# A change to a kernel

A Trainium2 kernel in raw Bass. Each change is traced through the code before it is run; then its result is given, and at the end why.

## The inputs

From the reference program:

~~~python
D_MODEL = 1024
BATCH = 1
SEQ = 256
DEPTH = 1
A_HEADS = 8
A_HEAD_DIM = 64
A_WIDTH = A_HEADS * A_HEAD_DIM
MOBA_BLOCK = 256
MOBA_TOPK = 3
MOBA_Q_CHUNK = 32
REL_BUCKETS = 32
REL_MAX_DIST = 128
B_HEADS = 8
B_HEAD_DIM = 64
B_WIDTH = B_HEADS * B_HEAD_DIM
DECAY_LORA = 64
AAA_LORA = 64
GATE_LORA = 160
GN_EPS = 64e-5
COL_A = 3 * A_WIDTH
COL_B = 3 * B_WIDTH + DECAY_LORA + AAA_LORA + GATE_LORA
COL_G = 2 * D_MODEL
TOTAL_IN = COL_A + COL_B + COL_G
PEER_HEADS = 8
PEER_NKEYS = 128
PEER_EXPERTS = PEER_NKEYS * PEER_NKEYS
PEER_TOPK = 16
PEER_QDIM = 256
PEER_HALF = PEER_QDIM // 2
PEER_CHUNK = 128
RMS_EPS = 1e-6
NEG = -1e30
kernel_name = 'moba_rwkv7_peer_hybrid'
_drawn_inputs = setup_inputs
def setup_inputs(seed: int = 0) -> dict:
    key = jax.random.key(seed)
    ks = jax.random.split(key, 26)
    f32 = jnp.float32
    L = DEPTH
    def nrm(k, shape, scale):
        return jax.random.normal(k, shape, f32) * scale
    ratio = jnp.arange(B_WIDTH, dtype=f32) / (B_WIDTH - 1)
    return {
        'x': nrm(ks[0], (BATCH, SEQ, D_MODEL), 1.0),
        'norm1_g': 1.0 + nrm(ks[1], (L, D_MODEL), 0.02),
        'w_in': nrm(ks[2], (L, D_MODEL, TOTAL_IN), D_MODEL ** -0.5),
        'rwkv_mu': jax.random.uniform(ks[3], (L, COL_B), f32),
        'w0': (-6.5 + 5.0 * ratio ** 0.85)[None, :] + nrm(ks[4], (L, B_WIDTH), 0.1),
        'w_lora_up': nrm(ks[5], (L, DECAY_LORA, B_WIDTH), 0.1),
        'a0': nrm(ks[6], (L, B_WIDTH), 0.1),
        'a_lora_up': nrm(ks[7], (L, AAA_LORA, B_WIDTH), AAA_LORA ** -0.5),
        'g_lora_up': nrm(ks[8], (L, GATE_LORA, B_WIDTH), GATE_LORA ** -0.5),
        'k_k': 0.85 + nrm(ks[9], (L, B_WIDTH), 0.05),
        'k_a': 1.0 + nrm(ks[10], (L, B_WIDTH), 0.05),
        'r_k': nrm(ks[11], (L, B_HEADS, B_HEAD_DIM), 0.1),
        'lnx_g': 1.0 + nrm(ks[12], (L, B_WIDTH), 0.02),
        'lnx_b': nrm(ks[13], (L, B_WIDTH), 0.02),
        'w_proj_a': nrm(ks[14], (L, A_WIDTH, D_MODEL), A_WIDTH ** -0.5),
        'w_proj_b': nrm(ks[15], (L, B_WIDTH, D_MODEL), B_WIDTH ** -0.5),
        'w_out': nrm(ks[16], (L, D_MODEL, D_MODEL), D_MODEL ** -0.5),
        'norm2_g': 1.0 + nrm(ks[17], (L, D_MODEL), 0.02),
        'peer_wq': nrm(ks[18], (L, D_MODEL, PEER_HEADS * PEER_QDIM), D_MODEL ** -0.5),
        'peer_subkeys': nrm(ks[19], (L, PEER_HEADS, 2, PEER_NKEYS, PEER_HALF), PEER_HALF ** -0.5),
        'peer_u': nrm(ks[20], (L, PEER_EXPERTS, D_MODEL), D_MODEL ** -0.5),
        'peer_v': nrm(ks[21], (L, PEER_EXPERTS, D_MODEL), 0.5),
        'rel_bias': nrm(ks[22], (A_HEADS, REL_BUCKETS), 0.5),
        'normf_g': 1.0 + nrm(ks[23], (D_MODEL,), 0.02),
    }
def setup_inputs(seed=0):
    import zlib
    import numpy as np
    out = dict(_drawn_inputs(seed))
    spreads = {}
    factors = {'lnx_g': 2.976, 'lnx_b': 2.873, 'normf_g': 2.902}
    for name, (base, spread) in spreads.items():
        noise = np.random.default_rng([zlib.crc32(name.encode()), seed]).standard_normal(out[name].shape)
        drawn = base * np.exp(spread * noise) if base else spread * noise
        out[name] = jnp.asarray(drawn.astype(out[name].dtype))
    for name, factor in factors.items():
        out[name] = (out[name] * factor).astype(out[name].dtype)
    return out
~~~

## The kernel

This version passes the check below. Parts that the changes do not touch are left out, as marked.

~~~python
import math
from contextlib import ExitStack
import concourse.bass as bass
from concourse import mybir
F32 = mybir.dt.float32
F32R = mybir.dt.float32r
BF16 = mybir.dt.bfloat16
U32 = mybir.dt.uint32
ALU = mybir.AluOpType
ACT = mybir.ActivationFunctionType
AX_X = mybir.AxisListType.X
P = 128
T = 256
NT = T // P
D = 1024
KT = D // P
HEADS = 8
HD = 64
W = HEADS * HD
CT = W // P
LORA = 64
GLORA = 160
NB_IN = 28
NB_GATE = 16
NKEYS = 128
TOPK = 16
RMS_EPS = 1e-6
GN_EPS = 64e-5
NEG = -1e30
LOWEST = -3.0e38
RAW = 4
HALF = NKEYS // 2
V_N1, V_N2, V_NF = 0, 8, 16
V_W0, V_A0, V_KK, V_KA, V_RK, V_LG, V_LB = 24, 28, 32, 36, 40, 44, 48
V_MU = 52
NMIX = 15
NVEC = V_MU + NMIX
C_ID, C_ONE, C_BLK, C_IOTA, C_M4, C_NM1, C_NM1T, C_LV = 0, 128, 256, 384, 512, 1024, 1152, 1280
LEVELS = [2, 4, 8, 16, 32, 64]
NCONST = C_LV + 128 * len(LEVELS)
def block_program(nc, x, w_in, w_proj, w_out, w_q, u_t, v_t, vecs, lora_wa, lora_g, rel_bias_t, bucket_onehot,
                  consts, subkeys_t, out):
    with ExitStack() as ctx:
        def sb(name, shape, dt=F32):
            return ctx.enter_context(nc.sbuf_tensor(name, shape, dt))
        def sem(name):
            return ctx.enter_context(nc.semaphore(name))
        arena_at = -(-nc.sbuf_base // 32) * 32
        arena = sb("arena", [P, P * T])
        xT = sb("xT", [P, KT, T])
        xh = sb("xh", [P, KT, T], F32R)
        xl = sb("xl", [P, KT, T], F32R)
        raw_at = -(-nc.sbuf_base // 32) * 32
        raw = sb("raw", [P, RAW, D])
        lo = nc.alloc_sbuf_tensor_at("lo", [P, RAW, D], F32R, offset=raw_at)
        hi = sb("hi", [P, RAW, D], F32R)
        con = sb("con", [P, NCONST])
        vec = sb("vec", [P, NVEC])
        i1T = sb("i1T", [P, T])
        i2T = sb("i2T", [P, T])
        gT = sb("gT", [P, T])
        oh1 = sb("oh1", [P, 2, 4, P])
        oh2 = sb("oh2", [P, 2, 4, P])
        small = sb("small", [P, 64])
        PS = ctx.enter_context(nc.psum_tensor("PS", [P, 8, 512], F32))
        bias_dram = nc.dram_tensor("bias_rows", [HEADS, P, 512], F32, kind="Internal").ap()
        ident = con[:, C_ID:C_ID + P]
        ones = con[:, C_ONE:C_ONE + P]
        blk = con[:, C_BLK:C_BLK + P]
        iota = con[:, C_IOTA:C_IOTA + P]
        mask4 = con[:, C_M4:C_M4 + 512]
        zeros = con[:, C_LV:C_LV + 256].bitcast(BF16)
        gh, gl = xh[:, 0:4, :], xl[:, 0:4, :]
        def area(a, n, *shape):
            v = arena[:, a:a + n]
            if len(shape) == 2:
                return v.rearrange("p (a b) -> p a b", b=shape[1])
            if len(shape) == 3:
                return v.rearrange("p (a b c) -> p a b c", b=shape[1], c=shape[2])
            return v
# ... lines 81 to 100 left out
        def slot(n):
            return area(R0 + 1024 * n, 1024, CT, T)
        gB, bonus, bh, kh, vtok = slot(0), slot(1), slot(4), slot(5), area(R0 + 6144, 1024, NT, W)
        KR = area(R0 + 2048, 2048, CT, 2, T)
# ... lines 105 to 108 left out
        E = area(R0 + 12288, CT * 2 * 129, CT, 2, 129)
# ... lines 110 to 113 left out
        X = area(R0 + 16384, 2048, 16, P)
        XT = area(R0 + 18432, 2048, 16, P)
# ... lines 116 to 118 left out
        ST = area(R0 + 24064, 256, CT, HD)
        osb, ocen, osq = area(R0 + 16384, 1024, CT, T), area(R0 + 17408, 1024, CT, T), area(R0 + 18432, 1024, CT, T)
        coef = area(0, P * T, P, T)
        qT = area(16384, 4096, 16, T)
        subk = area(20480, 2048, 16, P)
        S = area(22528, 4096, 2, 16, P)
        tv = area(26624, 512, 2, 256)
        ti = area(27136, 512, 2, 256).bitcast(U32)
        tif = area(27648, 512, 2, 256)
        cand = area(28160, 2048, HEADS, 256)
        eqt = area(30208, 2048, P, TOPK)
        bp = area(32256, 128).bitcast(U32)
        bpa = area(32384, 128).bitcast(U32)
        bpf = area(32512, 128)
        bvs = area(16384, 256, 2, P)
        i1s = area(16640, 256, 2, P)
        i2s = area(16896, 256, 2, P)
        landed = [sem(f"unit_landed{j}") for j in range(RAW)]
        hi_made = sem("hi_made")
        lo_dve = sem("lo_made_by_vector")
        lo_pool = sem("lo_made_by_gpsimd")
        unit_done = sem("unit_multiplied")
        act_evac = sem("act_evacuated")
        dve_evac = sem("dve_evacuated")
        dve_step = sem("dve_step")
        pe_step = sem("pe_step")
# ... lines 145 to 162 left out
        p1_ps, p1_sb, x_ps, x_sb = sem("p1_ps"), sem("p1_sb"), sem("x_ps"), sem("x_sb")
        g_ps, g_sb, sk_ps, sk_sb, st_ps, st_sb = (sem("g_ps"), sem("g_sb"), sem("sk_ps"), sem("sk_sb"), sem("st_ps"),
                                                  sem("st_sb"))
        o_ps, o_sb, mu_ps, cen_sb, var_ps, ob_made = (sem("o_ps"), sem("o_sb"), sem("mu_ps"), sem("cen_sb"),
                                                      sem("var_ps"), sem("ob_made"))
        y_made, h_made = sem("y_made"), sem("h_made")
        subk_in, score_ps, score_sb = sem("subk_in"), sem("score_ps"), sem("score_sb")
        shift_made, exp_made, picks_made, picks_ps, picks_sb = (sem("shift_made"), sem("exp_made"), sem("picks_made"),
                                                                sem("picks_ps"), sem("picks_sb"))
        hot_made, hot_ps, hot_dve, hot_act = sem("hot_made"), sem("hot_ps"), sem("hot_dve"), sem("hot_act")
        ge_made, coef_made, acc_open = sem("gelu_made"), sem("coef_made"), sem("acc_open")
        gh_made, gl_made, acc_done = sem("gh_made"), sem("gl_made"), sem("acc_done")
        zero_made = sem("zero_made")
        fin_ps, fin_sb, stored = sem("fin_ps"), sem("fin_sb"), sem("stored")
        U_IN, U_PROJ, U_OUT, U_Q, U_U, U_V = 0, 44, 52, 60, 76, 204
        U_END = 332
        block = ctx.enter_context(nc.Block())
        @block.sync
        def _(sp):
            def load(src, j):
                sp.dma_start(raw[:, j, :], src).then_inc(landed[j], 16)
            sp.dma_start(xin, x.rearrange("(n p) d -> p n d", p=P)).then_inc(x_in, 16)
            sp.dma_start(con[:], consts).then_inc(const_in, 16)
            sp.dma_start(vec[:], vecs).then_inc(const_in, 16)
            for j in range(RAW):
                load(w_in[j], j)
            with sp.Fori(1, U_PROJ // 4) as i:
                for j in range(RAW):
                    sp.wait_ge(unit_done, 4 * i + (j - 3))
                    load(w_in[4 * i + j], j)
            for dst, src in ((lwa, lora_wa), (lg0, lora_g[0:P]), (lg1[0:GLORA - P], lora_g[P:GLORA]),
                             (bonehot[0:33], bucket_onehot), (relb[0:32, 0:8], rel_bias_t)):
                sp.dma_start(dst, src).then_inc(lora_in, 16)
            for g in range(U_PROJ, U_OUT):
                sp.wait_ge(unit_done, g - 3)
                load(w_proj[g - U_PROJ], g % 4)
                if g == U_PROJ + 1:
                    sp.wait_ge(rows_sb, 1)
                    sp.dma_start(bias_dram, rowsb[0:HEADS, :].unsqueeze(1).to_broadcast([HEADS, P, 512])
                                 ).then_inc(rows_out, 16)
                    sp.wait_ge(rows_out, 16)
                    for qt, k0, nk in ((0, 0, P), (1, P, T)):
                        src = bass.AP(bias_dram.tensor, T - 1 - qt * P, [[511, P], [512 * P, HEADS], [1, nk]])
                        sp.dma_start(biasT[:, :, k0:k0 + nk], src).then_inc(bias_in, 16)
            for g in range(U_OUT, U_Q):
                sp.wait_ge(unit_done, g - 3)
                load(w_out[g - U_OUT], g % 4)
            with sp.Fori(0, 4) as i:
                for j in range(RAW):
                    sp.wait_ge(unit_done, 4 * i + (U_Q + j - 3))
                    load(w_q[4 * i + j], j)
            for j in range(RAW):
                sp.wait_ge(unit_done, U_U + j - 3)
                load(u_t[j], j)
            sp.wait_ge(h_made, 8)
            sp.dma_start(subk, subkeys_t).then_inc(subk_in, 16)
            with sp.Fori(1, 32) as i:
                for j in range(RAW):
                    sp.wait_ge(unit_done, 4 * i + (U_U + j - 3))
                    load(u_t[4 * i + j], j)
            for j in range(RAW):
                sp.wait_ge(unit_done, U_V + j - 3)
                load(v_t[j], j)
            with sp.Fori(1, 32) as i:
                for j in range(RAW):
                    sp.wait_ge(unit_done, 4 * i + (U_V + j - 3))
                    load(v_t[4 * i + j], j)
            for n in range(4):
                sp.wait_ge(fin_sb, n + 1)
                sp.dma_start(out.rearrange("(n p) d -> n p d", p=P)[n // 2, :, 512 * (n % 2):512 * (n % 2) + 512],
                             xin[:, n // 2, 512 * (n % 2):512 * (n % 2) + 512]).then_inc(stored, 16)
            sp.wait_ge(stored, 64)
        @block.tensor
        def _(pe):
            mm = nc.tensor.matmul
            def splits_ready(g, lo_sem, lo_count):
                pe.wait_ge(hi_made, g + 1)
                pe.wait_ge(lo_sem, lo_count)
            def product(ps, s, mh, ml, k0=0, k1=KT):
                for k in range(k0, k1):
                    c = slice(P * k, P * k + P)
                    mm(ps, hi[:, s, c], mh[:, k, :], start=(k == k0), stop=False)
                    mm(ps, hi[:, s, c], ml[:, k, :], start=False, stop=False)
                    last = mm(ps, lo[:, s, c], mh[:, k, :], start=False, stop=(k == k1 - 1))
                return last
            def sum_of_squares(n):
                pe.wait_ge(sq_made, n + 1)
                for k in range(KT):
                    last = mm(PS[:, 2, 0:T], ones, sq[:, k, :], start=(k == 0), stop=(k == KT - 1))
                last.then_inc(ss_made, 1)
# ... lines 253 to 263 left out
            with pe.Fori(0, U_PROJ // 4) as i:
                for j in range(4):
                    splits_ready(4 * i + j, lo_dve, 4 * i + (j + 1))
                    pe.wait_ge(act_evac, 4 * i + (j + 1))
                    product(PS[:, j % 2, 0:T], j, xh, xl).then_inc(unit_done, 1)
            evacs = U_PROJ
            pe.wait_ge(lora_in, 80)
            pe.wait_ge(dve_step, REL_ROW)
            mm(PS[0:8, 2, :], relb[0:33, 0:8], bonehot[0:33, :], start=True, stop=True).then_inc(rows_ps, 1)
            pe.wait_ge(act_evac, 2 + evacs)
            for n in range(NT):
                for c in range(CT):
# ... lines 276 to 305 left out
            for c in range(CT):
# ... lines 307 to 314 left out
                mm(PS[:, 5, 0:T], lg0[:, col], mix[:, 13, :], start=True, stop=False)
                mm(PS[:, 5, 0:T], lg1[0:32, col], mix[0:32, 14, :], start=False, stop=True).then_inc(lor_ps, 1)
            pe.wait_ge(kk_sq, 1)
            pe.wait_ge(oa_made, 2)
# ... lines 319 to 418 left out
            for g in range(U_PROJ, U_OUT):
                splits_ready(g, lo_pool, g - U_PROJ + 1)
                if g >= U_PROJ + 2:
                    pe.wait_ge(dve_evac, g - U_PROJ - 1)
                product(PS[:, g % 2, 0:T], g % 4, oh, ol, 0, 4)
                product(PS[:, g % 2, T:2 * T], g % 4, oh, ol, 4, 8).then_inc(unit_done, 1)
            pe.wait_ge(y_made, 8)
            for g in range(U_OUT, U_Q):
                splits_ready(g, lo_dve, g - 7)
                if g >= U_OUT + 2:
                    pe.wait_ge(h_made, g - U_OUT - 1)
                product(PS[:, g % 2, 0:T], g % 4, xh, xl).then_inc(unit_done, 1)
            sum_of_squares(1)
            pe.wait_ge(xn_made, 2)
            with pe.Fori(0, 4) as i:
                for j in range(4):
                    splits_ready(4 * i + (U_Q + j), lo_dve, 4 * i + (U_Q + j - 7))
                    pe.wait_ge(act_evac, 4 * i + (evacs + j + 1))
                    product(PS[:, j % 2, 0:T], j, xh, xl).then_inc(unit_done, 1)
            evacs += 16
            pe.wait_ge(act_evac, evacs + 2)
            pe.wait_ge(subk_in, 16)
            for m in range(8):
                n, q = m // 4, m % 4
                if m >= 4:
                    pe.wait_ge(score_sb, m - 3)
                for u in range(4 * q, 4 * q + 4):
                    last = mm(PS[:, 4 + m % 4, P * (u % 4):P * (u % 4) + P], qT[:, u, P * n:P * n + P], subk[:, u, :],
                              start=True, stop=True)
                last.then_inc(score_ps, 1)
            with pe.Fori(0, HALF // 4) as i:
                for j in range(4):
                    splits_ready(4 * i + (U_U + j), lo_pool, 4 * i + (8 + j + 1))
                    pe.wait_ge(act_evac, 4 * i + (evacs + j + 1))
                    product(PS[:, j % 2, 0:T], j, xh, xl).then_inc(unit_done, 1)
            evacs += HALF
            pe.wait_ge(picks_made, 1)
            pe.wait_ge(score_sb, 8)
            for b, src in ((2, i1s), (3, i2s), (4, bvs)):
                for n in range(NT):
                    last = nc.tensor.transpose(PS[:, b, P * n:P * n + P], src[:, n, :], ident)
                last.then_inc(picks_ps, 1)
            pe.wait_ge(picks_sb, 3)
            with pe.Fori(0, T // 8) as i:
                for f in range(2):
                    pe.wait_ge(hot_made, 2 * i + (f + 1))
                    pe.wait_ge(hot_dve, 2 * i + (f + 1))
                    pe.wait_ge(hot_act, 2 * i + (f + 1))
                    for k in range(4):
                        mm(PS[:, 5 + f, HALF * k:HALF * k + HALF], oh1[:, f, k, :], oh2[:, f, k, 0:HALF], start=True,
                           stop=True)
                        last = mm(PS[:, 2 + f, HALF * k:HALF * k + HALF], oh1[:, f, k, :], oh2[:, f, k, HALF:],
                                  start=True, stop=True)
                    last.then_inc(hot_ps, 1)
            with pe.Fori(0, HALF // 4) as i:
                for j in range(4):
                    splits_ready(4 * i + (U_U + HALF + j), lo_pool, 4 * i + (8 + HALF + j + 1))
                    pe.wait_ge(act_evac, 4 * i + (evacs + j + 1))
                    product(PS[:, j % 2, 0:T], j, xh, xl).then_inc(unit_done, 1)
            evacs += HALF
            pe.wait_ge(act_evac, evacs + 2)
            pe.wait_ge(zero_made, 1)
            for b in range(4):
                mm(PS[:, b, :], zeros[:, 0:P], zeros, start=True, stop=False, skip_group_check=True)
            with pe.Fori(0, NKEYS // 4) as i:
                for j in range(4):
                    splits_ready(4 * i + (U_V + j), lo_dve, 4 * i + (U_U + j - 7))
                    pe.wait_ge(gh_made, 4 * i + (j + 1))
                    pe.wait_ge(gl_made, 4 * i + (j + 1))
                    s = j
                    for k in range(KT):
                        o = PS[:, k // 2, T * (k % 2):T * (k % 2) + T]
                        c = slice(P * k, P * k + P)
                        mm(o, hi[:, s, c], gh[:, s, :], start=False, stop=False, skip_group_check=True)
                        mm(o, hi[:, s, c], gl[:, s, :], start=False, stop=False, skip_group_check=True)
                        last = mm(o, lo[:, s, c], gh[:, s, :], start=False, stop=False, skip_group_check=True)
                    last.then_inc(unit_done, 1)
            for b in range(4):
                mm(PS[:, b, :], zeros[:, 0:P], zeros, start=False, stop=True,
                   skip_group_check=True).then_inc(acc_done, 1)
            pe.wait_ge(h_made, 12)
            sum_of_squares(2)
            pe.wait_ge(xn_made, 3)
            for m in range(4):
                for k in range(4):
# ... lines 504 to 507 left out
        def _(act):
            def make_hi(G, j):
                act.wait_ge(landed[j], 16 * G + 16)
                nc.scalar.copy(hi[:, j, :], raw[:, j, :]).then_inc(hi_made, 1)
            def next_hi(G, j):
                make_hi(G if j < 2 else G + 1, (j + 2) % 4)
            def squares(n):
                act.wait_ge([xt_sb, h_made, h_made][n], [4, 8, 12][n])
                nc.scalar.activation(sq, xT[:], ACT.Square).then_inc(sq_made, 1)
                act.wait_ge(inv_made, n + 1)
                nc.scalar.activation(rstd, rstd, ACT.Sqrt).then_inc(root_made, 1)
# ... lines 519 to 521 left out
            with act.Fori(0, NB_IN // 4) as i:
                for j in range(4):
                    next_hi(i, j)
                    act.wait_ge(unit_done, 4 * i + (j + 1))
                    nc.scalar.copy(pT[:, 4 * i + j, :], PS[:, j % 2, 0:T]).then_inc(act_evac, 1)
            nc.scalar.preload_act_table(ACT.Sigmoid)
            with act.Fori(0, NB_GATE // 4) as i:
                for j in range(4):
                    next_hi(i + NB_IN // 4, j)
                    act.wait_ge(unit_done, 4 * i + (NB_IN + j + 1))
                    nc.scalar.activation(gates[:, 4 * i + j, :], PS[:, j % 2, 0:T], ACT.Sigmoid).then_inc(act_evac, 1)
            act.wait_ge(rows_ps, 1)
            nc.scalar.copy(rowsb[0:HEADS, :], PS[0:HEADS, 2, :]).then_inc(rows_sb, 1)
            for n in range(NT):
                act.wait_ge(vA_ps, n + 1)
                nc.scalar.copy(vtokA[:, n, :], PS[:, 3 + n, :]).then_inc(vA_sb, 1)
            act.wait_ge(mix_made, 1)
            nc.scalar.activation(mix[0:LORA, 12, :], mix[0:LORA, 12, :], ACT.Tanh).then_inc(lor_act, 1)
# ... lines 540 to 546 left out
            for h in range(HEADS):
                act.wait_ge(pt_ps, h + 1)
                nc.scalar.copy(PTs[:, h, :], PS[:, [0, 1, 5, 6][h % 4], 0:384]).then_inc(pt_sb, 1)
            act.wait_ge(oa_made, 2)
            for c in range(CT):
# ... lines 552 to 554 left out
                nc.scalar.activation(aB[:, c, :], PS[:, 1, 0:T], ACT.Sigmoid,
                                     bias=vec[:, V_A0 + c:V_A0 + c + 1]).then_inc(lor_sb, 1)
                nc.scalar.copy(gB[:, c, :], PS[:, 5, 0:T]).then_inc(lor_g, 1)
            act.wait_ge(kk_ss, 1)
            nc.scalar.activation(tmp.rearrange("p a b -> p (a b)"), PS[:, 3:5, :].rearrange("p a b -> p (a b)"),
# ... lines 560 to 569 left out
            for n, dst in enumerate((vtok[:, 0, :], vtok[:, 1, :], tokk, tokb)):
                act.wait_ge(tok_ps, n + 1)
                nc.scalar.copy(dst, PS[:, (0, 1, 3, 4)[n], :]).then_inc(tok_sb, 1)
            act.wait_ge(gn_inv, 1)
            nc.scalar.activation(osb, osb, ACT.Sqrt).then_inc(gn_root, 1)
            for g in range(U_PROJ, U_Q):
                next_hi(g // 4, g % 4)
            squares(1)
            with act.Fori(0, 4) as i:
                for j in range(4):
                    next_hi(i + U_Q // 4, j)
                    act.wait_ge(unit_done, 4 * i + (U_Q + j + 1))
                    nc.scalar.copy(qT[:, 4 * i + j, :], PS[:, j % 2, 0:T]).then_inc(act_evac, 1)
            for m in range(8):
                act.wait_ge(score_ps, m + 1)
                nc.scalar.copy(S[:, m // 4, 4 * (m % 4):4 * (m % 4) + 4, :].rearrange("p a b -> p (a b)"),
                               PS[:, 4 + m % 4, :]).then_inc(score_sb, 1)
            nc.scalar.preload_act_table(ACT.Gelu)
            with act.Fori(0, HALF // 4) as i:
                for j in range(4):
                    next_hi(i + U_U // 4, j)
                    act.wait_ge(unit_done, 4 * i + (U_U + j + 1))
                    nc.scalar.activation(coef[:, 4 * i + j, :], PS[:, j % 2, 0:T], ACT.Gelu).then_inc(act_evac, 1)
            act.wait_ge(shift_made, 2)
            nc.scalar.activation(bvs, bvs, ACT.Exp).then_inc(exp_made, 1)
            act.wait_ge(picks_ps, 3)
            act.sem_inc(hot_act, 2)
            with act.Fori(0, T // 8) as i:
                for f in range(2):
                    act.wait_ge(hot_ps, 2 * i + (f + 3))
                    nc.scalar.copy(coef[:, HALF:, bass.ds(8 * i + 4 * f, 4)],
                                   PS[:, 2 + f, 0:4 * HALF].rearrange("p (t k) -> p k t", t=4)).then_inc(hot_act, 1)
            nc.scalar.preload_act_table(ACT.Gelu)
            with act.Fori(0, HALF // 4) as i:
                for j in range(4):
                    next_hi(i + (U_U + HALF) // 4, j)
                    act.wait_ge(unit_done, 4 * i + (U_U + HALF + j + 1))
                    act.wait_ge(coef_made, 4 * i + (j + 1))
                    nc.scalar.activation(oh1[:, j % 2, 0:2, :].rearrange("p a b -> p (a b)"), PS[:, j % 2, 0:T],
                                         ACT.Gelu).then_inc(act_evac, 1)
            def v_unit(i, j, last=False):
                act.wait_ge(unit_done, 4 * i + (U_V + j - 3))
                nc.scalar.copy(gh[:, j, :], coef[:, 4 * i + j, :]).then_inc(gh_made, 1)
                if not last:
                    next_hi(i + U_V // 4, j)
            act.wait_ge(coef_made, HALF + 2)
            with act.Fori(0, NKEYS // 4 - 1) as i:
                for j in range(4):
                    v_unit(i, j)
            for j in range(4):
                v_unit(NKEYS // 4 - 1, j, j >= 2)
            squares(2)
        @block.gpsimd
        def _(pool):
            for g in range(U_PROJ, U_OUT):
                pool.wait_ge(hi_made, g + 1)
                nc.gpsimd.tensor_tensor(lo[:, g % 4, :], raw[:, g % 4, :], hi[:, g % 4, :].bitcast(F32),
                                        ALU.subtract).then_inc(lo_pool, 1)
            with pool.Fori(0, NKEYS // 4) as i:
                for j in range(4):
                    pool.wait_ge(hi_made, 4 * i + (U_U + j + 1))
                    nc.gpsimd.tensor_tensor(lo[:, j, :], raw[:, j, :], hi[:, j, :].bitcast(F32),
                                            ALU.subtract).then_inc(lo_pool, 1)
        @block.vector
        def _(dve):
            steps = [0]
            def link(ins):
                steps[0] += 1
                ins.then_inc(dve_step, 1)
                dve.wait_ge(dve_step, steps[0])
            V = nc.vector
            def make_lo(g, j):
                dve.wait_ge(hi_made, g)
                V.tensor_tensor(lo[:, j, :], raw[:, j, :], hi[:, j, :].bitcast(F32),
                                ALU.subtract).then_inc(lo_dve, 1)
            def per_channel(a):
                return vec[:, a:a + 1]
            def rms_scale(n, gain):
# ... lines 648 to 658 left out
                link(V.tensor_copy(xh[:], xn))
                V.tensor_tensor(xl[:], xn, xh[:].bitcast(F32), ALU.subtract).then_inc(xn_made, 1)
            V.memset(relb[0:64, :], NEG).then_inc(dve_step, 1)
            steps[0] += 1
# ... lines 663 to 668 left out
            with dve.Fori(0, U_PROJ // 4) as i:
                for j in range(4):
                    make_lo(4 * i + (j + 1), j)
            dve.wait_ge(act_evac, 2 + U_PROJ)
            dve.wait_ge(bias_in, 32)
            for h in range(HEADS):
# ... lines 675 to 693 left out
            def split_out(dst0, src):
                link(V.tensor_copy(oh[:, dst0[0]:dst0[1], :], src))
                return V.tensor_tensor(ol[:, dst0[0]:dst0[1], :], src, oh[:, dst0[0]:dst0[1], :].bitcast(F32),
                                       ALU.subtract)
# ... lines 698 to 752 left out
            def bcast4(a):
                return con[:, a:a + P].unsqueeze(1).to_broadcast([P, 4, P])
            def bank4(b):
                return PS[:, b, :].rearrange("p (a b) -> p a b", a=4)
# ... lines 757 to 774 left out
            for n in range(NT):
                dve.wait_ge(g_ps, n + 1)
                V.tensor_copy(Gs.rearrange("p (a b) -> p a b", a=2), PS[:, 0:3:2, 0:T]).then_inc(g_sb, 1)
                dve.wait_ge(sk_ps, n + 1)
                V.tensor_scalar(nSK[:, n, :], PS[:, 1, :], -1.0, None, ALU.mult).then_inc(sk_sb, 1)
                if n == 0:
                    dve.wait_ge(st_ps, 1)
# ... lines 782 to 813 left out
            for g in range(U_PROJ, U_OUT):
                k = g - U_PROJ
                dve.wait_ge(unit_done, g + 1)
                V.tensor_tensor(ya, PS[:, g % 2, 0:T], gates[:, k, :], ALU.mult)
                last = V.tensor_tensor(yb, PS[:, g % 2, T:2 * T], gates[:, KT + k, :], ALU.mult)
# ... lines 819 to 821 left out
                link(V.tensor_copy(xh[:, k, :], ya))
                V.tensor_tensor(xl[:, k, :], ya, xh[:, k, :].bitcast(F32), ALU.subtract).then_inc(y_made, 1)
                dve.wait_ge(y_made, k + 1)
            make_lo(U_OUT + 1, 0)
            make_lo(U_OUT + 2, 1)
            for g in range(U_OUT, U_Q):
                if g < U_Q - 2:
                    make_lo(g + 3, (g + 2) % 4)
                k = g - U_OUT
                dve.wait_ge(unit_done, g + 1)
                V.tensor_tensor(xT[:, k, :], xT[:, k, :], PS[:, g % 2, 0:T], ALU.add).then_inc(h_made, 1)
            dve.wait_ge(h_made, 8)
# ... lines 834 to 837 left out
            for n in range(NT):
                dve.wait_ge(score_sb, 8)
                def top16(values, vals, idx):
                    N = len(values)
# ... lines 842 to 866 left out
                for side, dst in ((0, i1s), (1, i2s)):
# ... lines 868 to 872 left out
                    link(V.tensor_tensor(eqt, bpf.unsqueeze(2).to_broadcast([P, P, TOPK]),
                                         iota[:, 0:TOPK].unsqueeze(1).to_broadcast([P, P, TOPK]), ALU.is_equal))
                    e4 = eqt.rearrange("p (h k) j -> p h k j", h=HEADS)
                    link(V.tensor_tensor(e4, e4, ti4[:, :, side, :].unsqueeze(2).to_broadcast([P, HEADS, TOPK, TOPK]),
                                         ALU.mult))
                    link(V.tensor_reduce(dst[:, n, :], eqt, AX_X, ALU.add))
                b3 = bvs[:, n, :].rearrange("p (h k) -> p h k", k=TOPK)
                V.tensor_copy(small[:, 0:8].unsqueeze(2), b3[:, :, 0:1]).then_inc(dve_step, 1)
                steps[0] += 1
# ... lines 882 to 884 left out
            dve.wait_ge(exp_made, 1)
            b4 = bvs.rearrange("p n (h k) -> p (n h) k", k=TOPK)
            link(V.tensor_reduce(small[:, 0:16], b4, AX_X, ALU.add))
            link(V.reciprocal(small[:, 16:32], small[:, 0:16]))
            V.tensor_tensor(b4, b4, small[:, 16:32].unsqueeze(2).to_broadcast([P, 16, TOPK]),
                            ALU.mult).then_inc(picks_made, 1)
            for b, dst in ((2, i1T), (3, i2T), (4, gT)):
                dve.wait_ge(picks_ps, b - 1)
                V.tensor_copy(dst[:], PS[:, b, 0:T]).then_inc(picks_sb, 1)
            dve.wait_ge(picks_sb, 3)
            def one_hots(i, f):
                dve.wait_ge(hot_ps, 2 * i + (f + 1))
                for k in range(4):
                    t = 8 * i + (4 * f + k)
                    V.tensor_scalar(oh1[:, f, k, :], iota, i1T[:, bass.ds(t, 1)], gT[:, bass.ds(t, 1)], ALU.is_equal,
                                    ALU.mult)
                    last = V.tensor_scalar(oh2[:, f, k, :], iota, i2T[:, bass.ds(t, 1)], None, ALU.is_equal)
                last.then_inc(hot_made, 1)
            def apply_gates(i, f):
                dve.wait_ge(hot_ps, 2 * i + (f + 3))
                c = coef[:, 0:HALF, bass.ds(8 * i + 4 * f, 4)]
                V.tensor_tensor(c, PS[:, 5 + f, 0:4 * HALF].rearrange("p (t k) -> p k t", t=4), c,
                                ALU.mult).then_inc(hot_dve, 1)
            dve.sem_inc(hot_dve, 2)
            dve.wait_ge(act_evac, 2 + U_PROJ + 16 + HALF)
            one_hots(0, 0)
            one_hots(0, 1)
            with dve.Fori(0, T // 8 - 1) as i:
                for f in range(2):
                    apply_gates(i, f)
                    one_hots(i + 1, f)
            for f in range(2):
                apply_gates(T // 8 - 1, f)
            dve.wait_ge(hot_act, 2 + T // 4)
            dve.sem_inc(coef_made, 2)
            with dve.Fori(0, HALF // 4) as i:
                for j in range(4):
                    dve.wait_ge(act_evac, 4 * i + (U_PROJ + 16 + HALF + j + 3))
                    c = coef[:, 4 * i + (HALF + j), :]
                    V.tensor_tensor(c, c, oh1[:, j % 2, 0:2, :].rearrange("p a b -> p (a b)"), ALU.mult).then_inc(coef_made, 1)
            with dve.Fori(0, NKEYS // 4) as i:
                for j in range(4):
                    make_lo(4 * i + (U_V + j + 1), j)
                    dve.wait_ge(gh_made, 4 * i + (j + 1))
                    V.tensor_tensor(gl[:, j, :], coef[:, 4 * i + j, :], gh[:, j, :].bitcast(F32),
                                    ALU.subtract).then_inc(gl_made, 1)
            for b in range(4):
                dve.wait_ge(acc_done, b + 1)
                V.tensor_tensor(xT[:, 2 * b:2 * b + 2, :], xT[:, 2 * b:2 * b + 2, :],
                                PS[:, b, :].rearrange("p (a b) -> p a b", a=2), ALU.add).then_inc(h_made, 1)
            dve.wait_ge(h_made, 12)
            rms_scale(2, V_NF)
            for m in range(4):
                dve.wait_ge(fin_ps, m + 1)
                V.tensor_copy(xin[:, m // 2, 512 * (m % 2):512 * (m % 2) + 512], PS[:, 4 + m, :]).then_inc(fin_sb, 1)
REL_ROW = 1
def chunk_head(m):
    return m // 8, HD * (m % 8 // 4), m % 4
def shape_constants(np):
# ... lines 944 to 946 left out
    c[:, C_ONE:C_ONE + P] = 1
    c[:, C_BLK:C_BLK + P] = r[:, None] // HD == r[None, :] // HD
    c[:, C_IOTA:C_IOTA + P] = r[None, :]
    strict, incl = r[None, :] > r[:, None], r[None, :] >= r[:, None]
    for n, m in enumerate((strict, incl, strict, incl)):
        c[:, C_M4 + P * n:C_M4 + P * n + P] = m
    def lower_left(n):
        t, s = r[:, None], r[None, :]
        return (t // (2 * n) == s // (2 * n)) & (t // n % 2 == 1) & (s // n % 2 == 0)
# ... lines 956 to 971 left out
def kernel(**inputs):
# ... lines 973 to 977 left out
    def units(w):
        n = w.shape[1] // P
        return _np.ascontiguousarray(w.reshape(KT, P, n, P).transpose(2, 1, 0, 3)).reshape(n, P, D)
    def cols(a):
        return a.reshape(-1, P).T
# ... lines 983 to 1011 left out
    for name, a in arrays.items():
        a = _np.ascontiguousarray(a)
        sent[f"in_{name}"] = a
        args.append(nc.dram_tensor(f"in_{name}", a.shape, _mybir.dt.from_np(a.dtype), kind="ExternalInput").ap())
    args.append(nc.dram_tensor("out_0", (T, D), F32, kind="ExternalOutput").ap())
# ... lines 1017 to 1020 left out
~~~

## The check

Each version is built for the chip and then run in the instruction-level simulator with its race detector on. The run must end, and the outputs must be finite and agree with the reference within bounds. A version can fail by a data race, a semaphore race, a deadlock, NaN or inf, wrong values, a read of memory that it has not written, or a refusal by the build. The simulator fills memory that was never written with NaN and refuses most reads of bytes that still belong to an earlier tile.

## Change 1, to the kernel above

~~~diff
--- before.py
+++ after.py
@@ -30,6 +30,7 @@
 LOWEST = -3.0e38
 RAW = 4
 HALF = NKEYS // 2
+PICKS_AT = 12
 V_N1, V_N2, V_NF = 0, 8, 16
 V_W0, V_A0, V_KK, V_KA, V_RK, V_LG, V_LB = 24, 28, 32, 36, 40, 44, 48
 V_MU = 52
@@ -61,6 +62,7 @@
         gT = sb("gT", [P, T])
         oh1 = sb("oh1", [P, 2, 4, P])
         oh2 = sb("oh2", [P, 2, 4, P])
+        gt = sb("gt", [P, 2, T])
         small = sb("small", [P, 64])
         PS = ctx.enter_context(nc.psum_tensor("PS", [P, 8, 512], F32))
         bias_dram = nc.dram_tensor("bias_rows", [HEADS, P, 512], F32, kind="Internal").ap()
@@ -130,9 +132,8 @@
         bp = area(32256, 128).bitcast(U32)
         bpa = area(32384, 128).bitcast(U32)
         bpf = area(32512, 128)
-        bvs = area(16384, 256, 2, P)
-        i1s = area(16640, 256, 2, P)
-        i2s = area(16896, 256, 2, P)
+        bvs, i1s, i2s = (con[:, C_M4 + 256 * n:C_M4 + 256 * n + 256].rearrange("p (a b) -> p a b", b=P)
+                         for n in range(3))
         landed = [sem(f"unit_landed{j}") for j in range(RAW)]
         hi_made = sem("hi_made")
         lo_dve = sem("lo_made_by_vector")
@@ -169,13 +170,14 @@
         subk_in, score_ps, score_sb = sem("subk_in"), sem("score_ps"), sem("score_sb")
         shift_made, exp_made, picks_made, picks_ps, picks_sb = (sem("shift_made"), sem("exp_made"), sem("picks_made"),
                                                                 sem("picks_ps"), sem("picks_sb"))
-        hot_made, hot_ps, hot_dve, hot_act = sem("hot_made"), sem("hot_ps"), sem("hot_dve"), sem("hot_act")
-        ge_made, coef_made, acc_open = sem("gelu_made"), sem("coef_made"), sem("acc_open")
+        hot_made = sem("hot_made")
+        hot_ps = sem("gates_made")
+        gates_used = sem("gates_used")
+        coef_made = sem("coef_made")
         gh_made, gl_made, acc_done = sem("gh_made"), sem("gl_made"), sem("acc_done")
         zero_made = sem("zero_made")
         fin_ps, fin_sb, stored = sem("fin_ps"), sem("fin_sb"), sem("stored")
         U_IN, U_PROJ, U_OUT, U_Q, U_U, U_V = 0, 44, 52, 60, 76, 204
-        U_END = 332
         block = ctx.enter_context(nc.Block())
         @block.sync
         def _(sp):
@@ -446,36 +448,34 @@
                     last = mm(PS[:, 4 + m % 4, P * (u % 4):P * (u % 4) + P], qT[:, u, P * n:P * n + P], subk[:, u, :],
                               start=True, stop=True)
                 last.then_inc(score_ps, 1)
-            with pe.Fori(0, HALF // 4) as i:
-                for j in range(4):
-                    splits_ready(4 * i + (U_U + j), lo_pool, 4 * i + (8 + j + 1))
-                    pe.wait_ge(act_evac, 4 * i + (evacs + j + 1))
-                    product(PS[:, j % 2, 0:T], j, xh, xl).then_inc(unit_done, 1)
-            evacs += HALF
+            def expert_unit(i, j):
+                splits_ready(4 * i + (U_U + j), lo_pool, 4 * i + (8 + j + 1))
+                pe.wait_ge(act_evac, 4 * i + (evacs + j + 1))
+                product(PS[:, j % 2, 0:T], j, xh, xl).then_inc(unit_done, 1)
+            with pe.Fori(0, PICKS_AT) as i:
+                for j in range(4):
+                    expert_unit(i, j)
             pe.wait_ge(picks_made, 1)
             pe.wait_ge(score_sb, 8)
             for b, src in ((2, i1s), (3, i2s), (4, bvs)):
                 for n in range(NT):
                     last = nc.tensor.transpose(PS[:, b, P * n:P * n + P], src[:, n, :], ident)
                 last.then_inc(picks_ps, 1)
+            with pe.Fori(PICKS_AT, HALF // 4) as i:
+                for j in range(4):
+                    expert_unit(i, j)
             pe.wait_ge(picks_sb, 3)
-            with pe.Fori(0, T // 8) as i:
-                for f in range(2):
-                    pe.wait_ge(hot_made, 2 * i + (f + 1))
-                    pe.wait_ge(hot_dve, 2 * i + (f + 1))
-                    pe.wait_ge(hot_act, 2 * i + (f + 1))
+            with pe.Fori(HALF // 4, NKEYS // 4) as i:
+                for j in range(4):
+                    expert_unit(i, j)
+                    n = 4 * i + (j - HALF)
+                    pe.wait_ge(hot_made, n + 1)
+                    pe.wait_ge(gates_used, n + 1)
                     for k in range(4):
-                        mm(PS[:, 5 + f, HALF * k:HALF * k + HALF], oh1[:, f, k, :], oh2[:, f, k, 0:HALF], start=True,
-                           stop=True)
-                        last = mm(PS[:, 2 + f, HALF * k:HALF * k + HALF], oh1[:, f, k, :], oh2[:, f, k, HALF:],
+                        last = mm(PS[:, 2 + j % 2, P * k:P * k + P], oh1[:, j % 2, k, :], oh2[:, j % 2, k, :],
                                   start=True, stop=True)
                     last.then_inc(hot_ps, 1)
-            with pe.Fori(0, HALF // 4) as i:
-                for j in range(4):
-                    splits_ready(4 * i + (U_U + HALF + j), lo_pool, 4 * i + (8 + HALF + j + 1))
-                    pe.wait_ge(act_evac, 4 * i + (evacs + j + 1))
-                    product(PS[:, j % 2, 0:T], j, xh, xl).then_inc(unit_done, 1)
-            evacs += HALF
+            evacs += NKEYS
             pe.wait_ge(act_evac, evacs + 2)
             pe.wait_ge(zero_made, 1)
             for b in range(4):
@@ -485,13 +485,12 @@
                     splits_ready(4 * i + (U_V + j), lo_dve, 4 * i + (U_U + j - 7))
                     pe.wait_ge(gh_made, 4 * i + (j + 1))
                     pe.wait_ge(gl_made, 4 * i + (j + 1))
-                    s = j
                     for k in range(KT):
                         o = PS[:, k // 2, T * (k % 2):T * (k % 2) + T]
                         c = slice(P * k, P * k + P)
-                        mm(o, hi[:, s, c], gh[:, s, :], start=False, stop=False, skip_group_check=True)
-                        mm(o, hi[:, s, c], gl[:, s, :], start=False, stop=False, skip_group_check=True)
-                        last = mm(o, lo[:, s, c], gh[:, s, :], start=False, stop=False, skip_group_check=True)
+                        mm(o, hi[:, j, c], gh[:, j, :], start=False, stop=False, skip_group_check=True)
+                        mm(o, hi[:, j, c], gl[:, j, :], start=False, stop=False, skip_group_check=True)
+                        last = mm(o, lo[:, j, c], gh[:, j, :], start=False, stop=False, skip_group_check=True)
                     last.then_inc(unit_done, 1)
             for b in range(4):
                 mm(PS[:, b, :], zeros[:, 0:P], zeros, start=False, stop=True,
@@ -585,39 +584,38 @@
                 nc.scalar.copy(S[:, m // 4, 4 * (m % 4):4 * (m % 4) + 4, :].rearrange("p a b -> p (a b)"),
                                PS[:, 4 + m % 4, :]).then_inc(score_sb, 1)
             nc.scalar.preload_act_table(ACT.Gelu)
-            with act.Fori(0, HALF // 4) as i:
+            with act.Fori(0, PICKS_AT) as i:
                 for j in range(4):
                     next_hi(i + U_U // 4, j)
                     act.wait_ge(unit_done, 4 * i + (U_U + j + 1))
                     nc.scalar.activation(coef[:, 4 * i + j, :], PS[:, j % 2, 0:T], ACT.Gelu).then_inc(act_evac, 1)
             act.wait_ge(shift_made, 2)
             nc.scalar.activation(bvs, bvs, ACT.Exp).then_inc(exp_made, 1)
-            act.wait_ge(picks_ps, 3)
-            act.sem_inc(hot_act, 2)
-            with act.Fori(0, T // 8) as i:
-                for f in range(2):
-                    act.wait_ge(hot_ps, 2 * i + (f + 3))
-                    nc.scalar.copy(coef[:, HALF:, bass.ds(8 * i + 4 * f, 4)],
-                                   PS[:, 2 + f, 0:4 * HALF].rearrange("p (t k) -> p k t", t=4)).then_inc(hot_act, 1)
             nc.scalar.preload_act_table(ACT.Gelu)
-            with act.Fori(0, HALF // 4) as i:
-                for j in range(4):
-                    next_hi(i + (U_U + HALF) // 4, j)
-                    act.wait_ge(unit_done, 4 * i + (U_U + HALF + j + 1))
-                    act.wait_ge(coef_made, 4 * i + (j + 1))
-                    nc.scalar.activation(oh1[:, j % 2, 0:2, :].rearrange("p a b -> p (a b)"), PS[:, j % 2, 0:T],
-                                         ACT.Gelu).then_inc(act_evac, 1)
-            def v_unit(i, j, last=False):
+            with act.Fori(PICKS_AT, HALF // 4) as i:
+                for j in range(4):
+                    next_hi(i + U_U // 4, j)
+                    act.wait_ge(unit_done, 4 * i + (U_U + j + 1))
+                    nc.scalar.activation(coef[:, 4 * i + j, :], PS[:, j % 2, 0:T], ACT.Gelu).then_inc(act_evac, 1)
+            with act.Fori(HALF // 4, NKEYS // 4) as i:
+                for j in range(4):
+                    next_hi(i + U_U // 4, j)
+                    act.wait_ge(unit_done, 4 * i + (U_U + j + 1))
+                    act.wait_ge(coef_made, 4 * i + (j + 1 - HALF))
+                    nc.scalar.activation(gt[:, j % 2, :], PS[:, j % 2, 0:T], ACT.Gelu).then_inc(act_evac, 1)
+            def make_gh(i, j):
                 act.wait_ge(unit_done, 4 * i + (U_V + j - 3))
-                nc.scalar.copy(gh[:, j, :], coef[:, 4 * i + j, :]).then_inc(gh_made, 1)
-                if not last:
+                nc.scalar.copy(gh[:, j % 4, :], coef[:, 4 * i + j, :]).then_inc(gh_made, 1)
+            act.wait_ge(coef_made, HALF + 2)
+            make_gh(0, 0)
+            make_gh(0, 1)
+            with act.Fori(0, NKEYS // 4 - 1) as i:
+                for j in range(4):
+                    make_gh(i, j + 2)
                     next_hi(i + U_V // 4, j)
-            act.wait_ge(coef_made, HALF + 2)
-            with act.Fori(0, NKEYS // 4 - 1) as i:
-                for j in range(4):
-                    v_unit(i, j)
-            for j in range(4):
-                v_unit(NKEYS // 4 - 1, j, j >= 2)
+            for j in range(2):
+                make_gh(NKEYS // 4 - 1, j + 2)
+                next_hi(U_V // 4 + NKEYS // 4 - 1, j)
             squares(2)
         @block.gpsimd
         def _(pool):
@@ -892,42 +890,44 @@
                 dve.wait_ge(picks_ps, b - 1)
                 V.tensor_copy(dst[:], PS[:, b, 0:T]).then_inc(picks_sb, 1)
             dve.wait_ge(picks_sb, 3)
-            def one_hots(i, f):
-                dve.wait_ge(hot_ps, 2 * i + (f + 1))
+            V.memset(coef[:, HALF:, :], 1.0).then_inc(coef_made, 2)
+            def one_hots(i, j):
+                dve.wait_ge(hot_ps, 4 * i + (j + 1))
                 for k in range(4):
-                    t = 8 * i + (4 * f + k)
-                    V.tensor_scalar(oh1[:, f, k, :], iota, i1T[:, bass.ds(t, 1)], gT[:, bass.ds(t, 1)], ALU.is_equal,
-                                    ALU.mult)
-                    last = V.tensor_scalar(oh2[:, f, k, :], iota, i2T[:, bass.ds(t, 1)], None, ALU.is_equal)
+                    t = 16 * i + (4 * j + k)
+                    V.tensor_scalar(oh1[:, j % 2, k, :], iota, i1T[:, bass.ds(t, 1)], gT[:, bass.ds(t, 1)],
+                                    ALU.is_equal, ALU.mult)
+                    last = V.tensor_scalar(oh2[:, j % 2, k, :], iota, i2T[:, bass.ds(t, 1)], None, ALU.is_equal)
                 last.then_inc(hot_made, 1)
-            def apply_gates(i, f):
-                dve.wait_ge(hot_ps, 2 * i + (f + 3))
-                c = coef[:, 0:HALF, bass.ds(8 * i + 4 * f, 4)]
-                V.tensor_tensor(c, PS[:, 5 + f, 0:4 * HALF].rearrange("p (t k) -> p k t", t=4), c,
-                                ALU.mult).then_inc(hot_dve, 1)
-            dve.sem_inc(hot_dve, 2)
-            dve.wait_ge(act_evac, 2 + U_PROJ + 16 + HALF)
+            def coefficients(i, j):
+                n = 4 * i + j
+                dve.wait_ge(hot_ps, n + 3)
+                dve.wait_ge(coef_made, n + 2)
+                c = coef[:, :, bass.ds(4 * n, 4)]
+                V.tensor_tensor(c, PS[:, 2 + j % 2, :].rearrange("p (t k) -> p k t", t=4), c,
+                                ALU.mult).then_inc(gates_used, 1)
+                dve.wait_ge(act_evac, n + (2 + U_PROJ + 16 + HALF + 1))
+                dve.wait_ge(gates_used, n + 3)
+                c = coef[:, n + HALF, :]
+                V.tensor_tensor(c, c, gt[:, j % 2, :], ALU.mult).then_inc(coef_made, 1)
+            dve.sem_inc(gates_used, 2)
             one_hots(0, 0)
             one_hots(0, 1)
-            with dve.Fori(0, T // 8 - 1) as i:
-                for f in range(2):
-                    apply_gates(i, f)
-                    one_hots(i + 1, f)
-            for f in range(2):
-                apply_gates(T // 8 - 1, f)
-            dve.wait_ge(hot_act, 2 + T // 4)
-            dve.sem_inc(coef_made, 2)
-            with dve.Fori(0, HALF // 4) as i:
-                for j in range(4):
-                    dve.wait_ge(act_evac, 4 * i + (U_PROJ + 16 + HALF + j + 3))
-                    c = coef[:, 4 * i + (HALF + j), :]
-                    V.tensor_tensor(c, c, oh1[:, j % 2, 0:2, :].rearrange("p a b -> p (a b)"), ALU.mult).then_inc(coef_made, 1)
+            dve.wait_ge(act_evac, 2 + U_PROJ + 16 + HALF)
+            with dve.Fori(0, T // 16 - 1) as i:
+                for j in range(4):
+                    coefficients(i, j)
+                    one_hots(i, j + 2)
+            for j in range(4):
+                coefficients(T // 16 - 1, j)
+                if j < 2:
+                    one_hots(T // 16 - 1, j + 2)
             with dve.Fori(0, NKEYS // 4) as i:
                 for j in range(4):
-                    make_lo(4 * i + (U_V + j + 1), j)
                     dve.wait_ge(gh_made, 4 * i + (j + 1))
                     V.tensor_tensor(gl[:, j, :], coef[:, 4 * i + j, :], gh[:, j, :].bitcast(F32),
                                     ALU.subtract).then_inc(gl_made, 1)
+                    make_lo(4 * i + (U_V + j + 1), j)
             for b in range(4):
                 dve.wait_ge(acc_done, b + 1)
                 V.tensor_tensor(xT[:, 2 * b:2 * b + 2, :], xT[:, 2 * b:2 * b + 2, :],
~~~

### Trace

1. Hunks in order.
   - `PICKS_AT = 12` is a constant. `gt` is a new SBUF tile [P, 2, T].
   - `bvs, i1s, i2s` move from the arena (16384 on) to `con` columns from `C_M4`.
   - `hot_dve` and `hot_act` go; `gates_used` arrives; `hot_ps` keeps its variable under a new string; `ge_made`, `acc_open` and `U_END` go.
   - PE: expert units run as three loops, and gate matmuls go into the third, on banks `2 + j % 2`; `s` becomes `j`.
   - ACT: exp comes after 48 units; the second-half Gelu goes to `gt`; `make_gh` runs two units ahead.
   - DVE: memset of the second half of `coef`, new `one_hots` and `coefficients`, and `gl` before `make_lo`.

2. Space. In bytes per partition: arena 131072; xT, xh, xl 24576; raw and hi 32768 (`lo` aliases raw); con 2048 columns, 8192; vec 268, padded 288; i1T, i2T, gT 3072; oh1 and oh2 8192; small 256; gt 2048. The sum is 210464. The Trainium skill's SBUF page gives about 208 KiB usable, 212992. It fits by about 2.5 KB on the printed allocations; lines 81 to 100 are not shown, nor is the starting `sbuf_base`.

3. Do the moved picks overwrite live constants? They cover columns 512 to 1279, which is `C_M4`, `C_NM1` and `C_NM1T`. `C_LV` starts at 1280, so `zeros` (1280 to 1535) is untouched, as are `ident` and `iota`. The masks belong to the earlier phase. DVE writes `i1s` after `dve.wait_ge(score_sb, 8)`, which lies behind the whole Q projection. PE reads them after `picks_made`. No clash is visible.

4. Memset of `coef[:, HALF:, :]`, arena 16384 to 32767. Old contents: qT and subk, read by PE before `score_ps`; S, tv, eqt and the like, read by DVE, the printed ones through `link`. The parts of `top16` left out are not guessed at. ACT writes only units 0 to 63, below 16384. The memset increments `coef_made` by 2. The Trainium skill's overview says compute semaphores increment by 1; whether the builder refuses 2 on a compute instruction is not shown, so a small doubt stays.

5. Counts of the gate pipeline, n = 0 to 63. `one_hots` waits `hot_ps >= n + 1`. The first needs 1 and the second 2 before any gate matmul, so two increments must come from omitted PE lines, exactly as the earlier version needed (its waits were 1 and 2 too). With that base, `hot_ps >= n + 1` means gates n-2 are multiplied, so `oh1[:, n % 2]` is free. The main loop ends at i = 14, j = 3, making `one_hots` 61; the tail makes 62 and 63. 64 groups of 4 tokens make 256.

6. PE gate n waits `gates_used >= n + 1`: `dve.sem_inc(gates_used, 2)` plus n-1 gate multiplies, so multiply n-2 has read bank 2 + n % 2. Four 128-column products fill one 512-column bank. Each reuse inside this loop is ordered.

7. `coefficients(n)`: the gate multiply waits `coef_made >= n + 2`, the previous Gelu multiply. The Gelu multiply waits `gates_used >= n + 3`, its own gate multiply, and `act_evac >= n + 127`, which with the base of 2 is unit 64 + n. Before the loop, `act_evac >= 126` covers the first 64 Gelus. The second half starts at 1.0 and takes gates token by token and Gelu by unit; the factors commute. ACT's `gt` write n waits `coef_made >= n + 1`, so `coefficients(n-2)` has read that slot. This part holds.

8. Can it deadlock? At unit 48 PE waits `picks_made`, which needs ACT's exp, which needs `shift_made` from DVE, which needs only scores. Unit 64 + n needs the evacuation of unit 62 + n, which needs `coefficients(n-4)`, which needs gate n-4, earlier on PE. No cycle.

9. `make_gh` ahead by two. Unit v+2 waits `unit_done >= U_V + v - 1`, so V unit v-2, the slot's last reader, is finished. At the start `coef_made >= HALF + 2` = 66 means all expert products were evacuated, so xh may be overwritten. The loop makes hi up to V unit 125 and gh up to 125; the tail makes 126 and 127. `gl` follows `gh_made`, and its slot is free by the same wait. The DVE order `gl` then `make_lo` asks for nothing that comes later.

10. What follows the last gates on PE? The next writers of banks 2 and 3 are
   `mm(PS[:, b, :], zeros[:, 0:P], zeros, start=True, ...)` for b = 0 to 3. Before them come `pe.wait_ge(act_evac, evacs + 2)` and `pe.wait_ge(zero_made, 1)`. With evacs = 60 + 128 = 188 the first wait is 190: ACT has evacuated unit 127, n = 63.
   What does that imply about DVE? ACT's evacuation n = 63 waits `coef_made >= 64`, which is 2 + 62, so `coefficients(61)` is finished. It says nothing about `coefficients(62)` or `(63)`.

11. Do PE's own gate waits help? Gate 63 waits `hot_made >= 64` and `gates_used >= 64`, which is multiply 61 done. DVE's tail order is `coefficients` 61, `one_hots` 63, `coefficients` 62, `coefficients` 63. Multiply 62 reads `PS[:, 2, :]` and multiply 63 reads `PS[:, 3, :]`. Both come after everything PE has waited on. They would be covered by `gates_used` 65 and 66, which no PE line waits for before the zero matmuls; the next PE wait tied to them is `gh_made`, through ACT's `coef_made >= 66`, and that stands after the zero matmuls.

12. Could `zero_made` close it? Its increment is not printed. The printed DVE text from the picks to the end does not contain it, nor do the printed ACT and Pool tails. Its place is therefore earlier than these multiplies. In the old code ACT read banks 2 and 3 before its second-half Gelus, so `act_evac` covered the reads; now DVE is the reader and the chain is gone.

13. Consequence: the zero matmul on bank 2 and DVE's multiply 62 touch the same bytes unordered, and bank 3 with multiply 63 likewise. The Trainium skill's PSUM page says that TensorE writing while VectorE reads one bank and quadrant is not arbitrated and raises a collision. If the zero lands first, the gates of tokens 248 to 255 also turn to zero.

14. Weighing: the missing order does not depend on timing, so a race detector should meet it on any schedule. Wrong values are a possible companion, and the increment of 2 and the space are smaller doubts. The forecast is a data race on PSUM banks 2 and 3 between the zeroing matmuls and the last two gate multiplies.

Verdict before the run: it fails with a data race (chance of passing: 6 in 100).

### Result

The version failed with a data race.

~~~text
PsumBankConflict: PSUM bank conflict (core 0): PE WRITE(PS) and the earlier DVE READ(PS) both use PSUM bank 2, partitions 0-31, and nothing orders them: the earlier instruction is DVE instruction #1250 and engine PE is only synchronized with DVE instructions through #1249.
Prior Instruction I-4353 : DVE TensorTensor wait:S[coef_made]>=64 out=[dt.float32@arena_set+248:[[32768, 128], [256, 128], [1, 4]]] in=[dt.float32@PS_set+1024:[[4096, 128], [1, 128], [128, 4]], dt.float32@arena_set+248:[[32768, 128], [256, 128], [1, 4]]] op=AluOpType.mult  update:S[gates_used]++1
Current Instruction I-2225 :  PE Matmult out=[dt.float32@PS_set+1024:[[4096, 128], [1, 512]]] in=[dt.bfloat16@con_set+2560:[[4096, 128], [1, 512]], dt.bfloat16@con_set+2560:[[4096, 128], [1, 128]]] start_tensor_calc=True stop_tensor_calc=False tile_size=(128, 128) tile_position=(0, 0) 
~~~

## Trying a fix

Steps 10 to 13 already found it. The DVE instruction with `S[coef_made]>=64` and arena offset 248 is gate multiply 62 (62 + 2, 4 * 62), reading bank 2; the PE write is the zero matmul for b = 2. A repair needs `gates_used` 66, covering bank 3 too.

~~~diff
--- before.py
+++ after.py
@@ -478,4 +478,5 @@
             evacs += NKEYS
             pe.wait_ge(act_evac, evacs + 2)
+            pe.wait_ge(gates_used, 2 + T // 4)
             pe.wait_ge(zero_made, 1)
             for b in range(4):
~~~

`gates_used` ends at 2 + 64 = 66, so the new wait counts every gate multiply before either bank is zeroed. It cannot close a cycle: multiply 63 needs `hot_ps` 66 and `coef_made` 65, both supplied by work that needs nothing behind this wait. No space is added. The remaining risk is a second fault hidden in the two-ahead `make_gh` pipeline or in left-out lines; the printed counts there agree, so passing is likely. Chance of passing: 88 in 100.

The patched version passed the check.

The message named only bank 2, but the passing run covers bank 3 as well: the count of 66 puts both last multiplies before the zero matmuls, and the detector found no further fault. The patched version was not run on a chip. The patch cures the fault with one wait and keeps the whole change. It gives up only the chance for the zero matmuls on banks 0 and 1 to run before the last two gate multiplies, and for the one on bank 2 to run before multiply 63. No printed line shows another place to mend.

## Why change 1 failed

The deciding rule is the one on the Trainium skill's PSUM page: a TensorE write and a VectorE read of one bank and quadrant need an order between them. In the earlier kernel ACT read banks 2 and 3 before its second-half Gelus, so `act_evac` covered those reads. On a chip, where the two overlap in time, a collision is raised and reads go wrong, with zeroed gates possible (not run).

The trace in hindsight. The forecast was right, by the real cause, and steps 10 and 11 decided it. Recounted, one detail of step 11 is false: the next PE wait tied to those multiplies is not `gh_made` but the `lo_dve` wait in `splits_ready`, which comes before it, since DVE makes the first V unit's `lo` after `coefficients(63)`. That wait also stands after the zero matmuls, so the forecast is untouched.

Step 12 inferred the place of `zero_made` from left-out lines; the message shows that it does not order multiply 62. Step 5's base of two for `hot_ps` also rested on left-out PE lines.

The doubts about space (step 2) and the increment of 2 (step 4) are settled for the build and simulator, since the patched version keeps both and passed.

To carry over. When the reading of a PSUM bank moves from one engine to another, recount every later wait that guarded the bank's next writer, using the final iterations: a wait on the old reader may stop short of the new reader's last reads.
